# A change to a kernel

A Trainium2 kernel in raw Bass. Each change is traced through the code before it is run; then its result is given, and at the end why.

## The inputs

From the reference program:

~~~python
D_MODEL = 1024
BATCH = 1
SEQ = 256
DEPTH = 2
CTX_LEN = 256
GRID_W = 64
N_MIXERS = 4
Q_BLOCK = 128
ROPE_THETA = 10000.0
NORM_EPS = 1e-6
N_MOD = 9
D_FF = 2816
NEG_INF = -1e30
DA_QK_DIM = 64
DA_HEADS = D_MODEL // (2 * DA_QK_DIM)
DA_V_DIM = 2 * DA_QK_DIM
DA_QKV = 2 * DA_HEADS * 2 * DA_QK_DIM + DA_HEADS * DA_V_DIM
GA_HEAD_DIM = 128
GA_HEADS = D_MODEL // GA_HEAD_DIM
GA_KV_HEADS = 2
MLA_HEADS = 16
MLA_Q_RANK = 256
MLA_KV_RANK = 128
MLA_NOPE_DIM = 64
MLA_ROPE_DIM = 32
MLA_V_DIM = 64
SWA_HEAD_DIM = 64
SWA_HEADS = D_MODEL // SWA_HEAD_DIM
SWA_KV_HEADS = 2
WINDOW = 128
BAND = Q_BLOCK + 2 * WINDOW
ROPE_THETA_2 = 500000.0
ROPE_DIM = 16
DSA_HEADS = 8
DSA_HEAD_DIM = 64
DSA_NOPE_DIM = DSA_HEAD_DIM - ROPE_DIM
DSA_KV_RANK = 128
DSA_V_DIM = 64
IDX_HEADS = 4
IDX_DIM = 64
INDEX_TOPK = 256
SB_HEADS = 8
SB_HEAD_DIM = 64
ML_HEADS = 4
ML_HEAD_DIM = 128
ML_CHUNK = 64
ML_CONV = 4
N_BRANCHES = 3
BRANCH_WIDTH = 512
DSA_Q_WIDTH = DSA_HEADS * DSA_HEAD_DIM
def setup_inputs(seed=0):
    out = dict(first_inputs(seed))
    for name, value in second_inputs(seed + 1).items():
        if name != "x":
            out[name + "_2"] = value
    return out
def setup_inputs(seed=0):
    import zlib
    import numpy as np
    out = dict(_drawn_inputs(seed))
    spreads = {}
    factors = {'da_subln': 4.095,
     'ga_q_norm': 8.0,
     'ga_k_norm': 8.0,
     'dsa_kv_norm_w_2': 8.0,
     'ml_i_bias_2': 182.065,
     'ml_f_bias_2': 3.047,
     'ml_norm_w_2': 8.0,
     'norm_w_2': 4.714,
     'final_norm_w_2': 22.691}
    for name, (base, spread) in spreads.items():
        noise = np.random.default_rng([zlib.crc32(name.encode()), seed]).standard_normal(out[name].shape)
        drawn = base * np.exp(spread * noise) if base else spread * noise
        out[name] = __import__('jax').numpy.asarray(drawn.astype(out[name].dtype))
    for name, factor in factors.items():
        out[name] = (out[name] * factor).astype(out[name].dtype)
    return out
~~~

## The kernel

This version passes the check below. Parts that the changes do not touch are left out, as marked.

~~~python
from contextlib import ExitStack
import math
import numpy as np
import concourse.bass as bass
from concourse import mybir
F32 = mybir.dt.float32
F32R = mybir.dt.float32r
ACT = mybir.ActivationFunctionType
ALU = mybir.AluOpType
AX = mybir.AxisListType
P = 128
D = 1024
KC = D // P
S = 256
TT = 2 * S
DEPTH = 2
GRID_W = 64
N_MOD = 9
D_FF = 2816
FT = D_FF // P
# ... lines 21 to 36 left out
NW = 3
# ... lines 38 to 42 left out
FFN_SUBS = (0, 2, 3, 5)
FIRST = "apaapaaa"
FIRST_A, FIRST_P = FIRST.count("a"), FIRST.count("p")
ADA_IN = [[1] * FT, [1] * FT, [1] * 12 + [0] * 10, [0] * FT]
ADA_OUT = [[1] * 6 + [0] * 5, [1, 1] + [0] * 9, [0] * 11, [0] * 11]
ADA_JOBS = [(0, 2 * s) for s in range(FIRST_P, 12)] + [(sub, 2 * s) for sub in range(1, 6) for s in range(12)]
ADA_BY = [FIRST_A + sum(map(sum, ADA_IN[:f + 1])) + sum(map(sum, ADA_OUT[:f + 1])) for f in range(4)]
assert ADA_BY[-1] == len(ADA_JOBS)
OUT_BANK = [4, 5, 6, 7, 0, 1, 2, 3]
MADE_IN = [(0, 1, 2), (3, 4), (5,), ()]
# ... lines 53 to 84 left out
NCOLS = _n
TABS = dict(swap_pair=P, ident=P, ones=P)
# ... lines 87 to 89 left out
for _tabs in (TABS, HTABS):
    _n = 0
    for _name, _w in _tabs.items():
# ... lines 93 to 100 stand in the diff
    with ExitStack() as ctx:
        def sem(name):
            return ctx.enter_context(nc.semaphore(name))
# ... lines 104 to 106 left out
        def place(region, name, cols, dtype=F32):
            t = nc.alloc_sbuf_tensor_at(name, [P, cols], dtype, offset=at[region])
# ... lines 109 to 114 left out
        hT = place("fixed", "hT", KC * TT)
        cols = place("fixed", "cols", NCOLS + NCOLS % 2)
        tabs = place("fixed", "tabs", NTABS)
# ... lines 118 to 124 left out
        modC = place("fixed", "modC", 6 * 16)
        small = place("fixed", "small", 256)
        rstd = place("fixed", "rstd", TT)
# ... lines 128 to 136 left out
        yT = place("mixer", "yT", KC * TT)
        sq = place("mixer", "sq", KC * TT)
# ... lines 139 to 188 left out
        ps = [ctx.enter_context(nc.psum_tensor(f"ps{i}", [P, 512], F32)) for i in range(8)]
        bankA, bankV, bankN, bankM = ps[0:2], ps[2:4], ps[4], ps[5]
# ... lines 191 to 193 left out
        half_done = sem("half_done")
        part_done = sem("part_done")
        acc_ready = sem("acc_ready")
        acc_step = sem("acc_step")
        crow_ready = sem("crow_ready")
# ... lines 199 to 205 stand in the diff
        a_free = sem("a_free")
        v_free = sem("v_free")
# ... lines 208 to 210 left out
        gate_ready = sem("gate_ready")
        sq_ready = sem("sq_ready")
        ss_done = sem("ss_done")
        rstd_ready = sem("rstd_ready")
        t_ready = sem("t_ready")
        u_ready = sem("u_ready")
        ulo_ready = sem("ulo_ready")
        hhi_ready = sem("hhi_ready")
# ... lines 219 to 224 stand in the diff
        rope_ready = sem("rope_ready")
        hs_done = sem("hs_done")
# ... lines 227 to 248 left out
        def tab(name, a=0, b=None):
            n = TAB_AT[name]
            if name in TABS:
                return tabs[:, n + a:n + (TABS[name] if b is None else b)]
            return htabs[:, n + a:n + (HTABS[name] if b is None else b)]
# ... lines 254 to 273 left out
        DA_UNITS = [(h, qt, 0 if qt < 2 else S) for h in range(DA_HEADS) for qt in range(4)]
        GA_UNITS = [(h, qt, 0) for h in range(GA_HEADS) for qt in range(2)]
# ... lines 276 to 282 stand in the diff
                nonlocal n
                for _ in range(count):
                    if n >= NRING:
                        before = n - NRING
                        if KINDS[before] == "w":
                            sp.wait_ge(wlo_ready, 2 * NTH_OF_KIND[before])
                        elif KINDS[before] == "p":
                            sp.wait_ge(pmod_done, NTH_OF_KIND[before])
                        else:
                            sp.wait_ge(acc_ready, NTH_OF_KIND[before])
# ... lines 293 to 299 stand in the diff
            sp.dma_start(trig[:, :], trig_in[0]).then_inc(trig_ready, 16)
            load(FT + FT // 2 + ADA_BY[0] - FIRST_A + 16)
            sp.wait_ge(rope_ready, 16)
            sp.dma_start(trig[:, :], trig_in[1]).then_inc(trig_ready, 16)
            load(2 * (FT + FT // 2) + ADA_BY[2] - ADA_BY[0] + 10)
            sp.wait_ge(acc_ready, len(ADA_JOBS))
            sp.dma_start(htabs[:, :], htabs_in).then_inc(htabs_ready, 16)
            sp.wait_ge(rope_ready, 26)
            sp.dma_start(trig[:, :], trig_in[2]).then_inc(trig_ready, 16)
            load(FT + FT // 2 - 4 + 8)
            for lay in range(DEPTH):
# ... lines 311 to 317 stand in the diff
            assert n == NSLOTS
            sp.wait_ge(t_ready, T_READY_END)
            sp.dma_start(out, uT[:, 0:KC * S]).then_inc(out_done, 16)
            sp.wait_ge(out_done, 16)
        @block.tensor
# ... lines 323 to 329 stand in the diff
                mm(bank, hi, x_hi, start=first, stop=False)
                mm(bank, hi, x_lo, start=False, stop=False)
                return mm(bank, lo, x_hi, start=False, stop=last)
            def weights(h):
                pe.wait_ge(wlo_ready, h + 1)
            def bank_a():
                nonlocal a
                if a >= 2:
                    pe.wait_ge(a_free, a - 1)
# ... lines 339 to 346 left out
            def column(bank, T, xh, xl, stride, ready=None, seen=0, per=1):
                nonlocal H
                for k in range(KC):
                    if ready is not None:
                        pe.wait_ge(ready, seen - (KC - 1 - k) * per)
                    at_k = slice(k * stride, k * stride + T)
                    last = three(bank[:, 0:T], half_hi(H, k * P, (k + 1) * P), half_lo(H, k * P, (k + 1) * P),
# ... lines 354 to 359 stand in the diff
                for k in range(KC):
                    pe.wait_ge(ready, seen - (KC - 1 - k) * per)
                    at_k = slice(k * stride, k * stride + T)
                    for b in range(2):
                        last = three(banks[b][:, 0:T], half_hi(H + b, k * P, (k + 1) * P),
                                     half_lo(H + b, k * P, (k + 1) * P), xh[:, at_k], xl[:, at_k], k == 0, k == KC - 1)
                        if k == KC - 1:
                            last.then_inc(half_done, 1)
                H += 2
            def shifts(s):
                pe.wait_ge(w_ready[PE_SLOT[s] % NRING], 16 * (PE_SLOT[s] // NRING + 1))
                for t in range(2):
                    to = 2 * (2 * s + t)
# ... lines 373 to 377 left out
            def norm_term(c, T, ready, seen, src=sq, stride=TT):
                nonlocal norms
                if c == 0 and norms:
                    pe.wait_ge(rstd_ready, norms)
                pe.wait_ge(ready, seen + c + 1)
                last = mm(bankN[:, 0:T], tab("ones"), src[:, c * stride:c * stride + T],
                          start=c == 0, stop=c == KC - 1)
                if c == KC - 1:
                    last.then_inc(ss_done, 1)
                    norms += 1
            def norm_sum(T, ready, seen, src=sq, stride=TT):
                for c in range(KC):
                    norm_term(c, T, ready, seen, src, stride)
# ... lines 391 to 397 left out
            def ffn_out(T):
                nonlocal H, hids, y_seen
                def chunk(j, m):
                    h = (hids + j) % NH * TT
                    return three(ps[OUT_BANK[m]][:, 0:T], half_hi(H + j, m * P, (m + 1) * P),
                                 half_lo(H + j, m * P, (m + 1) * P), h_hi[:, h:h + T], h_lo[:, h:h + T],
                                 j == 0, j == FT - 1)
                for j in range(FT - NW):
                    weights(H + j)
                    pe.wait_ge(hlo_ready, hids + j + 1)
                    for m in range(KC):
                        if j == 0:
                            if OUT_BANK[m] == 4:
                                pe.wait_ge(rstd_ready, norms)
                            elif OUT_BANK[m] in (0, 1):
                                pe.wait_ge(a_free, a - 1 + OUT_BANK[m])
                            elif OUT_BANK[m] in (2, 3):
# ... lines 415 to 435 stand in the diff
                    weights(H)
                    column(bank_a(), T, xh, xl, stride)
            def values(toks, xh=u_hi, xl=u_lo, stride=TT, after=None):
                nonlocal H, parts
                for t in range(toks):
                    if t == 0:
                        weights(H)
                    bank = bank_a()[:, 0:256]
                    for k in range(KC):
# ... lines 445 to 451 left out
                        if t == toks - 1 and k % 4 == 3:
                            last.then_inc(half_done, 1)
# ... lines 454 to 459 left out
            def rotate(swap, src):
                nonlocal rots
                mm(bank_v()[:, 0:S], tab(swap), src, start=True, stop=True).then_inc(rot_done, 1)
# ... lines 463 to 498 left out
                blend(N - 1)
                units += N
# ... lines 501 to 513 stand in the diff
            for s in range(FIRST_P):
                shifts(s)
            for sub in range(6):
                T = S if sub == 5 else TT
                norm_sum(T, sq_ready, sq_seen)
                sq_seen += KC
                ulo_seen += KC * (T // S)
                if sub in FFN_SUBS:
# ... lines 522 to 525 left out
                first = a
                two_columns([bank_a(), bank_a()], S if sub == 4 else T, u_hi, u_lo, TT, ulo_ready, ulo_seen, T // S)
                if sub == 1:
                    project(14, TT)
                    for s in range(4):
                        def rope_tile(t, s=s):
                            m = 4 * s + t
                            pe.wait_ge(a_free, first + m + 1)
# ... lines 534 to 536 left out
                    pe.wait_ge(a_free, a)
# ... lines 538 to 551 left out
                    for h in range(DA_HEADS):
                        pe.wait_ge(o_free, ofree - DA_HEADS + h + 1)
                        if h >= 2:
                            pe.wait_ge(hr_ready, hss - 1)
                        mm(bankV[h % 2][:, 0:TT], tab("ones"), osq[:, h * TT:(h + 1) * TT],
# ... lines 557 to 563 stand in the diff
                    values(4)
                    for t in range(10):
                        w = S if t < 8 else TT
# ... lines 567 to 569 left out
                        pe.wait_ge(a_free, first + t + 1)
                        mm(ps[6 + t % 2][:, 0:w], tab("ones"), sq[:, n:n + w],
# ... lines 572 to 578 left out
                    pe.wait_ge(a_free, a)
                    specs = []
                    for h, qt, klo in GA_UNITS:
                        def scores(banks, h=h, qt=qt):
                            kv = GA_K + h // 4 * TT
                            return mm(banks[0][:, 0:TT], mix[:, GA_Q + h * S + qt * P:GA_Q + h * S + (qt + 1) * P],
                                      mix[:, kv:kv + TT], start=True, stop=True)
                        specs.append(dict(
                            scores=scores, kt=4, col=qt * P, first=qt == 0,
                            prob=lambda b, kt: mix[:, GA_PROB + b * 512 + kt * P:GA_PROB + b * 512 + (kt + 1) * P],
                            value=lambda kt, h=h: mix[:, GA_V_AT + kt * 256 + h // 4 * P:GA_V_AT + kt * 256 + (h // 4 + 1) * P],
# ... lines 590 to 596 stand in the diff
                ulo_seen += KC
                two_columns([bank_a(), bank_a()], S, uh2, ul2, S, ulo_ready, ulo_seen)
                project(1, S, uh2, ul2, S)
                weights(H)
                column(bank_v(), S, uh2, ul2, S)
                project(2 + 4 + 4 + 4 + 8, S, uh2, ul2, S)
                pe.wait_ge(a_free, a - 24)
                mm(ps[7][:, 0:S], tab("ones"), tile(zt, 0), start=True, stop=True).then_inc(hs_done, 1)
# ... lines 605 to 641 left out
                pe.wait_ge(a_free, a)
# ... lines 643 to 674 left out
                def sb_first(h):
                    n = 8 * lay + h
                    if n >= 2:
                        pe.wait_ge(b2["sp"], n - 1)
# ... lines 679 to 682 left out
                def sb_second(h):
# ... lines 684 to 687 left out
                    pe.wait_ge(b2["sp"], n + 1)
# ... lines 689 to 742 left out
                for g in range(BRANCHES):
                    for half in range(4):
# ... lines 745 to 747 left out
                        for t in range(2):
# ... lines 749 to 753 left out
                            last.then_inc(half_done if t else part_done, 1)
# ... lines 755 to 765 left out
        def _(act):
# ... lines 767 to 769 left out
            t_seen = h_seen = hid = mid = units = ofree = o_n = 0
# ... lines 771 to 779 left out
            def high():
                nonlocal K
                if K < HALVES:
                    n = HALF_SLOT[K]
                    act.wait_ge(w_ready[n % NRING], 16 * (n // NRING + 1))
                    f(half_hi(K, 0, HALF), ringed(n, K % 2 * HALF, (K % 2 + 1) * HALF), ACT.Copy).then_inc(whi_ready, 1)
                    K += 1
            def used():
                nonlocal H
                H += 1
                act.wait_ge(half_done, H)
                high()
            def squares(T, ready, seen, step_of, to=sq, src_stride=TT):
                for c in range(KC):
                    if ready is not None:
                        act.wait_ge(ready, seen + (c + 1) * step_of)
                    f(to[:, c * src_stride:c * src_stride + T], hT[:, c * src_stride:c * src_stride + T],
                      ACT.Square).then_inc(sq_ready, 1)
            def exp_ln_tables():
                nc.scalar.preload_act_table_set("natural_log_exp_and_others")
            def norm(T):
                nonlocal norms
                norms += 1
                act.wait_ge(ss_done, norms)
                rms_inverse(rstd[:, 0:T], bankN[:, 0:T], D).then_inc(rstd_ready, 1)
            def modulate(sub, T):
                nonlocal t_seen
                for c in range(KC):
                    for s in range(T // S):
                        t_seen += 1
                        act.wait_ge(t_ready, t_seen)
                        piece = slice(c * TT + s * S, c * TT + (s + 1) * S)
                        f(u_hi[:, piece], uT[:, piece], ACT.Identity,
                          bias=modt[:, sub * 48 + 2 * c + s:sub * 48 + 2 * c + s + 1]).then_inc(u_ready, 1)
            def ffn(T, nth):
                nonlocal a, v, hid
                nc.scalar.preload_act_table_set("silu_and_others")
                def hidden_high(j):
# ... lines 818 to 820 left out
                    f(h_hi[:, b:b + T], hidden[:, j * T:(j + 1) * T], ACT.Copy).then_inc(hhi_ready, 1)
                    hid += 1
                for j in range(FT):
                    used()
                    f(hidden[:, j * T:(j + 1) * T], bankA[a % 2][:, 0:T], ACT.Silu).then_inc(a_free, 1)
                    a += 1
                    if j == FT - 2:
# ... lines 828 to 831 left out
                for j in range(FT - NW):
                    used()
                    if j + NH < FT:
# ... lines 835 to 842 stand in the diff
                for m in range(count):
                    used()
                    evacuate(m, bankA[a % 2]).then_inc(a_free, 1)
                    a += 1
            def value_tiles(toks, evacuate):
                nonlocal a, parts
                for t in range(toks):
                    if t < toks - 1:
                        parts += 1
                        act.wait_ge(part_done, parts)
                    else:
                        used()
# ... lines 855 to 864 stand in the diff
                N = len(specs)
                def exponentials(u):
# ... lines 867 to 875 left out
                def turned(u):
# ... lines 877 to 880 left out
                    f(dst, src, ACT.Copy).then_inc(pt_ready, 1)
# ... lines 882 to 894 left out
                        output(u - 2)
                units += N
# ... lines 897 to 918 stand in the diff
                    tiles(16, lambda m, bank: f(qk[:, m * TT:(m + 1) * TT], bank[:, :], ACT.Copy))
                    for s in range(4):
                        value_tiles(4, lambda t, bank, s=s: f(
                            mix[:, DA_V_AT + t * D + s * 256:DA_V_AT + t * D + (s + 1) * 256], bank[:, 0:256], ACT.Copy))
# ... lines 923 to 935 left out
                    def head_high(h):
                        act.wait_ge(hn_ready, h + 1)
                        f(u_hi[:, h * TT:(h + 1) * TT], uT[:, h * TT:(h + 1) * TT], ACT.Copy).then_inc(ohi_ready, 1)
                    for h in range(DA_HEADS):
# ... lines 940 to 942 left out
                        b = (h % 2) * TT
                        rms_inverse(hr[:, b:b + TT], bankV[h % 2][:, :], DA_V).then_inc(hr_ready, 1)
# ... lines 945 to 951 stand in the diff
                        w = S if t < 8 else TT
                        n = t * S if t < 8 else GA_K + (t - 8) * TT
                        f(mix[:, n:n + w], bank[:, 0:w], ACT.Copy)
                        return f(sq[:, n:n + w], bank[:, 0:w], ACT.Square)
                    tiles(8, qk_tile)
                    tiles(2, lambda t, bank: qk_tile(t, bank, 8))
                    value_tiles(4, lambda t, bank: f(
                        mix[:, GA_V_AT + t * 256:GA_V_AT + (t + 1) * 256], bank[:, 0:256], ACT.Copy))
# ... lines 960 to 973 left out
                        specs.append(spec)
                    def head_out(h, bank):
# ... lines 976 to 988 stand in the diff
                else:
                    squares(S, h_ready, h_seen - KC, 1, sq2, S)
                norm(S)
                for c in range(KC):
                    t_seen += 1
                    act.wait_ge(t_ready, t_seen)
                    f(tile(uh2, c), tile(t2, c), ACT.Copy).then_inc(u_ready, 1)
# ... lines 996 to 1031 left out
                f(ckvn[:, :], ps[7][:, 0:2 * P], ACT.Copy).then_inc(b2["ckvt_ready"], 1)
# ... lines 1033 to 1040 left out
                for h in range(DSA_HEADS):
                    act.wait_ge(b2["qabs"], 8 * lay + h + 1)
                    f(tile(qabs, h), bankA[a % 2][:, 0:S], ACT.Copy).then_inc(a_free, 1)
# ... lines 1044 to 1053 left out
                def branch_high(j):
                    act.wait_ge(b2["br_ready"], 12 * lay + j + 1)
                    f(tile(br_hi, j), tile(zt, j), ACT.Copy).then_inc(b2["brhi_ready"], 1)
                for h in range(SB_HEADS + 1):
                    n = 8 * lay + h
                    if h < SB_HEADS:
                        act.wait_ge(b2["z_full"], n + 1)
                        if h >= 2:
                            act.wait_ge(b2["sp"], n - 1)
# ... lines 1063 to 1071 left out
                f(small[:, SM_LN + 40:SM_LN + 48], small[:, SM_GCOL + 8:SM_GCOL + 16], ACT.Exp,
                  scale=-1.0).then_inc(b2["mx"], 1)
                for h in range(ML_HEADS):
                    act.wait_ge(b2["mdist"], 4 * lay + h + 1)
                    f(sx(h % 2, 2), sx(h % 2, 0), ACT.Exp, scale=-1.0).then_inc(b2["mw"], 1)
# ... lines 1077 to 1082 left out
                for g in range(BRANCHES):
                    for half in range(4):
                        used()
                        if g == BRANCHES - 1:
                            for m in (2 * half, 2 * half + 1):
                                act.wait_ge(b2["mixed"], KC * lay + m + 1)
                                f(tile(uh2, m), tile(mixed, m), ACT.Copy).then_inc(b2["mixhi"], 1)
# ... lines 1090 to 1094 left out
            squares(S, v_free, v - KC, 1, sq2, S)
            norm(S)
            assert H == K == HALVES
        @block.vector
        def _(dve):
            ts, tt, stt = nc.vector.tensor_scalar, nc.vector.tensor_tensor, nc.vector.scalar_tensor_tensor
# ... lines 1101 to 1107 stand in the diff
                steps += 1
            def step(ins):
                mark(ins)
                dve.wait_ge(dve_step, steps)
            def scale(sub):
                lay, k = sub // 3, sub % 3
                g = (lay * 6 + 2 * k) * 16
                stt(modA[:, sub * 16:(sub + 1) * 16], modt[:, sub * 48 + 16:sub * 48 + 32], 1.0,
                    col("norm_g", g, 16), ALU.add, ALU.mult).then_inc(mod_ready, 1)
            def gate(sub):
                lay, k = sub // 3, sub % 3
                g = (lay * 6 + 2 * k + 1) * 16
                stt(modC[:, sub * 16:(sub + 1) * 16], modt[:, sub * 48 + 32:sub * 48 + 48], 1.0 if k == 1 else 0.5,
                    col("norm_g", g, 16), ALU.mult, ALU.mult).then_inc(gate_ready, 1)
            def ada_half():
# ... lines 1123 to 1126 left out
                to = sub * 48 + 2 * (tile0 + t)
                bias = (sub // 3 * 72 + sub % 3 * 24 + tile0 + t) * 2
                for c in range(2):
                    if t == 1:
                        dve.wait_ge(acc_step, 3 * adas + 1 + c)
                    elif adas and c == 0:
                        dve.wait_ge(acc_step, 3 * adas)
                    elif adas:
                        dve.wait_ge(acc_ready, adas)
# ... lines 1136 to 1138 left out
                    last.then_inc(acc_ready if (t, c) == (1, 1) else acc_step, 1)
                ada_halves += 1
                adas += t
            def low():
                nonlocal K
                if K < HALVES:
                    dve.wait_ge(whi_ready, K + 1)
                    tt(half_lo(K, 0, HALF), ringed(HALF_SLOT[K], K % 2 * HALF, (K % 2 + 1) * HALF),
                       half_hi(K, 0, HALF).bitcast(F32), ALU.subtract).then_inc(wlo_ready, 1)
                    K += 1
            def pre(sub, T):
# ... lines 1150 to 1152 left out
                dve.wait_ge(rstd_ready, norms)
                def low_part(j):
# ... lines 1155 to 1158 left out
                    stt(u_lo[:, piece], uT[:, piece], shift, u_hi[:, piece].bitcast(F32),
                        ALU.add, ALU.subtract).then_inc(ulo_ready, 1)
                behind = 3
                pieces = KC * (T // S)
                for j in range(pieces):
                    c, s = divmod(j, T // S)
                    if j >= behind:
                        low_part(j - behind)
                    n = c * TT + s * S
                    k = sub * 16 + 2 * c + s
# ... lines 1169 to 1204 stand in the diff
                    dve.wait_ge(hhi_ready, hids + 1)
                    tt(h_lo[:, b:b + T], hidden[:, j * T:(j + 1) * T], h_hi[:, b:b + T].bitcast(F32),
                       ALU.subtract).then_inc(hlo_ready, 1)
                    hids += 1
                for j in range(FT):
                    for _ in range(ADA_IN[nth][j]):
                        ada_half()
                    low()
# ... lines 1213 to 1215 left out
                    dve.wait_ge(a_free, a + 1)
                    dve.wait_ge(half_done, H + 2)
                    h = hidden[:, j * T:(j + 1) * T]
                    tt(h, bankV[v % 2][:, 0:T], h, ALU.mult).then_inc(v_free, 1)
                    a, v, H = a + 1, v + 1, H + 2
                    for _ in range(ADA_IN[nth][j]):
                        ada_half()
                    low()
                for j in range(FT - NW):
                    if j % 2:
                        for _ in range(2 * ADA_OUT[nth][j // 2]):
                            ada_half()
# ... lines 1228 to 1254 stand in the diff
                dve.wait_ge(rot_done, rots)
                tt(scratch, bankV[v % 2][:, 0:S], sin, ALU.mult).then_inc(v_free, 1)
                v += 1
                step(tt(x, x, cos, ALU.mult))
                dve.wait_ge(v_free, v)
                tt(x, x, scratch, ALU.add).then_inc(rope_ready, 1)
            def head_norm(x, gain, r):
                nonlocal hns
                hns += 1
                dve.wait_ge(hr_ready, hns)
                stt(x, x, gain, r, ALU.mult, ALU.mult).then_inc(hn_ready, 1)
            def softmax_units(specs, ni, scale, mix_lambda=False):
                nonlocal units
                N = len(specs)
                def maxima(u):
# ... lines 1270 to 1284 left out
                    ts(small[:, k + 2:k + 2 + ni], peak, -scale, None, ALU.mult).then_inc(max_ready, 1)
                def probabilities(u):
# ... lines 1287 to 1290 left out
                    if mix_lambda:
                        mark(ts(p[0], p[0], small[:, k + 6:k + 7], None, ALU.mult))
                        step(ts(small[:, k + 7:k + 8], small[:, k + 7:k + 8], small[:, SM_NLAM:SM_NLAM + 1], None, ALU.mult))
                        stt(p[0], p[1], small[:, k + 7:k + 8], p[0], ALU.mult, ALU.add).then_inc(p_ready, 1)
                    else:
                        ts(p[0], p[0], small[:, k + 6:k + 7], None, ALU.mult).then_inc(p_ready, 1)
                maxima(0)
                for u in range(N):
                    if u + 1 < N:
# ... lines 1300 to 1306 stand in the diff
            for s in range(2 * FIRST_A):
                ada_half()
            dve.wait_ge(acc_ready, FIRST_A)
            dve.wait_ge(acc_step, 3 * FIRST_A)
            scale(0)
            dve.wait_ge(act_step, 1)
            mark(ts(small[:, SM_SUBG:SM_SUBG + 1], col("subln"), 1.0 - LAMBDA_INIT, None, ALU.mult))
            stt(small[:, SM_NLAM:SM_NLAM + 1], small[:, SM_LAM + 1:SM_LAM + 2], LAMBDA_INIT,
# ... lines 1315 to 1325 stand in the diff
                    lows(16)
                    dve.wait_ge(trig_ready, 16)
                    for s in range(4):
                        for t in range(4):
                            if t == 3:
                                lows(2)
# ... lines 1332 to 1334 left out
                    a, parts = a + 32, parts + 12
# ... lines 1336 to 1344 left out
                    def head_low(h):
                        nonlocal o_n
                        o_n += 1
                        dve.wait_ge(ohi_ready, o_n)
                        b = slice(h * TT, (h + 1) * TT)
                        tt(u_lo[:, b], uT[:, b], u_hi[:, b].bitcast(F32), ALU.subtract).then_inc(olo_ready, 1)
                    for h in range(DA_HEADS):
                        head_norm(uT[:, h * TT:(h + 1) * TT], small[:, SM_SUBG:SM_SUBG + 1],
                                  hr[:, (h % 2) * TT:(h % 2 + 1) * TT])
# ... lines 1354 to 1361 stand in the diff
                    for t in range(10):
                        w = S if t < 8 else TT
# ... lines 1364 to 1371 left out
                    specs = [(lambda b, i: ps[2 * b][:, :], None,
                              lambda b: [mix[:, GA_PROB + b * 512:GA_PROB + (b + 1) * 512]]) for _ in GA_UNITS]
                    softmax_units(specs, 1, GA_HD ** -0.5)
                    for h in range(GA_HEADS):
# ... lines 1376 to 1384 stand in the diff
            for lay in range(DEPTH):
                norms += 1
                if lay == 0:
                    ones = mlv[:, :].rearrange("p (g e) -> p g e", e=129)[:, :, 128:129]
                    mark(nc.vector.memset(ones, 1.0))
                gaps = pad[:, 0:8 * PADW].rearrange("p (m w) -> p m w", w=PADW)
                mark(nc.vector.memset(gaps[:, :, 0:4], 0.0))
                dve.wait_ge(rstd_ready, norms)
                behind = 2
                for c in range(KC + behind):
                    if c < KC:
                        stt(tile(t2, c), tile(hT, c), col("norm2", lay * KC + c),
                            rstd[:, 0:S], ALU.mult, ALU.mult).then_inc(t_ready, 1)
# ... lines 1398 to 1404 left out
                dve.wait_ge(half_done, H + 1)
                gate = bankV[v % 2]
# ... lines 1407 to 1412 left out
                ts(rows(6), gate_rows("ml_f"), gate_bias("ml_f"), None, ALU.add).then_inc(v_free, 1)
# ... lines 1414 to 1431 left out
                tt(rows(4), rows(5), rows(3),
                   ALU.add).then_inc(b2["gates_ready"], 1)
                dve.wait_ge(b2["iwT_done"], lay + 1)
                step(nc.vector.tensor_copy(iwn[:, :], ps[6][:, 16:24]))
                for qt in range(2):
                    w = P * (qt + 1)
                    sc = score[:, qt * S:qt * S + w]
                    for h in range(IDX_HEADS):
                        dve.wait_ge(b2["idx_done"], 8 * lay + 4 * qt + h + 1)
                        dst = sc if h == 0 else tile(tmp, h % 2, 0, w)
                        ts(dst, bankV[v % 2][:, 0:w], 0.0, iwn[:, qt * 4 + h:qt * 4 + h + 1], ALU.max,
                           ALU.mult).then_inc(v_free, 1)
# ... lines 1444 to 1484 left out
                for j in range(4):
                    dve.wait_ge(b2["o_pair"], 12 * lay + j + 1)
                    tt(tile(zt, j), bankV[j % 2][:, 0:S], tile(zt, j), ALU.mult).then_inc(b2["br_ready"], 1)
# ... lines 1488 to 1592 left out
                for g in range(BRANCHES):
                    for m in range(KC):
# ... lines 1595 to 1600 left out
                        gate = tile(merge, g * KC + m)
                        to = tile(mixed, m)
# ... lines 1603 to 1638 left out
class Stream:
# ... lines 1640 to 1642 left out
    def slot(self, *tiles):
        at = 0
        for w, c0, c1 in tiles:
            k, width = w.shape[0] // P, c1 - c0
            to = self.a[self.n, :, at:at + k * width].reshape(P, k, width)
# ... lines 1648 to 1662 left out
    def ada(sub, part=range(12)):
# ... lines 1664 to 1710 left out
        for k, to in GATE_ROWS.items():
# ... lines 1712 to 1726 left out
def pack_columns(z):
# ... lines 1728 to 1737 left out
    parts = dict(cond=pair, ada_b=twice(z["ada_b"]), norm_g=twice(z["norm_g"]), lam=lam,
# ... lines 1739 to 1781 left out
def kernel(**inputs):
# ... lines 1783 to 1793 left out
    tabs, htabs, trig = tables()
# ... lines 1795 to 1804 left out
~~~

## The check

Each version is built for the chip and then run in the instruction-level simulator with its race detector on. The run must end, and the outputs must be finite and agree with the reference within bounds. A version can fail by a data race, a semaphore race, a deadlock, NaN or inf, wrong values, a read of memory that it has not written, or a refusal by the build. The simulator fills memory that was never written with NaN and refuses most reads of bytes that still belong to an earlier tile.

## Change 1, to the kernel above

~~~diff
--- before.py
+++ after.py
@@ -93,8 +93,8 @@
         TAB_AT[_name] = _n
         _n += _w
 NTABS, NHTABS = sum(TABS.values()), sum(HTABS.values())
-T_READY_1 = 5 * 2 * 2 * KC + 2 * KC
-T_READY_END = T_READY_1 + KC * (DEPTH + 1)
+T_READY_END = 5 * 2 * KC + KC + KC * (DEPTH + 1)
+ADDED = KC - 3
 GATE_ROWS = dict(idx_w=0, ml_i=32, ml_f=64)
 SM_UNIT, SM_NLAM, SM_SUBG, SM_LAM, SM_GCOL, SM_TOP, SM_LN = 0, 60, 61, 62, 64, 80, 96
 def program(nc, wk, x_in, cols_in, crow_in, tabs_in, htabs_in, trig_in, uk_in, uv_in, out):
@@ -199,7 +199,8 @@
         condb_ready = sem("condb_ready")
         x_ready = sem("x_ready")
         pmod_done = sem("pmod_done")
-        const_ready = sem("const_ready")
+        cols_ready = sem("cols_ready")
+        tabs_ready = sem("tabs_ready")
         htabs_ready = sem("htabs_ready")
         trig_ready = sem("trig_ready")
         uw_ready = sem("uw_ready")
@@ -219,6 +220,9 @@
         hlo_ready = sem("hlo_ready")
         y_done = sem("y_done")
         ysq_ready = sem("ysq_ready")
+        ysum_ready = sem("ysum_ready")
+        ysum_step = sem("ysum_step")
+        yr_ready = sem("yr_ready")
         y_copied = sem("y_copied")
         h_ready = sem("h_ready")
         rot_done = sem("rot_done")
@@ -276,7 +280,7 @@
         block = ctx.enter_context(nc.Block())
         @block.sync
         def _(sp):
-            sp.dma_start(cols[:, 0:NCOLS], cols_in).then_inc(const_ready, 16)
+            sp.dma_start(cols[:, 0:NCOLS], cols_in).then_inc(cols_ready, 16)
             sp.dma_start(condb[:, :], crow_in).then_inc(crow_ready, 16)
             n = 0
             def load(count):
@@ -293,7 +297,7 @@
                     sp.dma_start(ringed(n, 0, SLOT), wk[n * P:(n + 1) * P, :]).then_inc(w_ready[n % NRING], 16)
                     n += 1
             load(2)
-            sp.dma_start(tabs[:, :], tabs_in).then_inc(const_ready, 16)
+            sp.dma_start(tabs[:, :], tabs_in).then_inc(tabs_ready, 16)
             load(2)
             sp.dma_start(hT[:, :], x_in).then_inc(x_ready, 16)
             load(len(FIRST) - 4 + NRING)
@@ -311,7 +315,7 @@
                 if lay:
                     sp.wait_ge(b2["o_pair"], 12 * lay - 8)
                 else:
-                    sp.wait_ge(h_ready, 5 * 2 * KC + KC)
+                    sp.wait_ge(h_ready, 6 * KC)
                 sp.dma_start(wuk[:, :], uk_in[lay]).then_inc(uw_ready, 16)
                 sp.dma_start(wuv[:, :], uv_in[lay]).then_inc(uw_ready, 16)
                 load(47 if lay == 0 else 39)
@@ -323,7 +327,7 @@
         def _(pe):
             mm = nc.tensor.matmul
             H = a = v = parts = norms = 0
-            sq_seen = ulo_seen = y_seen = h_seen = 0
+            sq_seen = ulo_seen = y_seen = h_seen = y_sums = 0
             rots = hss = units = ofree = hids = 0
             o_seen = 0
             def three(bank, hi, lo, x_hi, x_lo, first, last):
@@ -354,6 +358,21 @@
                                  xh[:, at_k], xl[:, at_k], k == 0, k == KC - 1)
                 last.then_inc(half_done, 1)
                 H += 1
+            def y_sums_early(T, each, seen):
+                nonlocal y_sums
+                pe.wait_ge(rstd_ready, norms)
+                y_sums += 1
+                pe.wait_ge(ysum_ready, y_sums)
+                mm(bankN[:, 0:T], tab("ones"), sq[:, 0:T], start=True, stop=False)
+                pe.wait_ge(each, seen + ADDED + 1)
+                mm(bankN[:, 0:T], tab("ones"), sq[:, ADDED * TT:ADDED * TT + T], start=False, stop=False)
+            def y_sums_late(T, each, seen):
+                nonlocal norms
+                for c in range(ADDED + 1, KC):
+                    pe.wait_ge(each, seen + c + 1)
+                    last = mm(bankN[:, 0:T], tab("ones"), sq[:, c * TT:c * TT + T], start=False, stop=c == KC - 1)
+                last.then_inc(ss_done, 1)
+                norms += 1
             def two_columns(banks, T, xh, xl, stride, ready, seen, per=1):
                 nonlocal H
                 weights(H + 1)
@@ -415,21 +434,24 @@
                                 pe.wait_ge(v_free, v - 3 + OUT_BANK[m])
                         last = chunk(j, m)
                     last.then_inc(half_done, 1)
-                weights(H + FT - 1)
-                pe.wait_ge(hlo_ready, hids + FT)
-                for m in range(KC):
-                    for j in range(FT - NW, FT):
-                        last = chunk(j, m)
-                        if m == KC - 1:
-                            last.then_inc(half_done, 1)
-                    if m < KC - 1:
+                tail = [(m, j) for m in range(KC) for j in range(FT - NW, FT)]
+                tail.sort(key=lambda mj: (max(mj[0], 2), mj[1] == FT - 1, mj[0], mj[1]))
+                weights(H + FT - 2)
+                pe.wait_ge(hlo_ready, hids + FT - 1)
+                for n, (m, j) in enumerate(tail):
+                    if tail.index((0, FT - 1)) == n:
+                        weights(H + FT - 1)
+                        pe.wait_ge(hlo_ready, hids + FT)
+                    if (m, j) == (KC - 1, FT - NW):
+                        y_sums_early(T, ysq_ready, y_seen)
+                    last = chunk(j, m)
+                    if m == KC - 1:
+                        last.then_inc(half_done, 1)
+                    elif j == FT - 1:
                         last.then_inc(y_done, 1)
-                    if m >= 2:
-                        norm_term(m - 2, T, ysq_ready, y_seen)
                 H += FT
                 hids += FT
-                for c in range(KC - 2, KC):
-                    norm_term(c, T, ysq_ready, y_seen)
+                y_sums_late(T, ysq_ready, y_seen)
                 y_seen += KC
             def project(tiles, T, xh=u_hi, xl=u_lo, stride=TT):
                 for m in range(tiles):
@@ -501,13 +523,17 @@
             def project_out(T):
                 nonlocal o_seen
                 o_seen += KC
+                first = a
                 for m in range(KC):
                     weights(H)
+                    if m == KC - 1:
+                        y_sums_early(T, a_free, first)
                     if m:
                         column(bank_a(), T, u_hi, u_lo, TT)
                     else:
                         column(bank_a(), T, u_hi, u_lo, TT, olo_ready, o_seen)
-            pe.wait_ge(const_ready, 32)
+                y_sums_late(T, a_free, first)
+            pe.wait_ge(tabs_ready, 16)
             pe.wait_ge(dve_step, 1)
             mm(ps[7][:, 0:2], tab("ones"), small[:, 0:2], start=True, stop=True).then_inc(lam_sum, 1)
             pe.wait_ge(cond_ready, 1)
@@ -557,7 +583,6 @@
                            start=True, stop=True).then_inc(hs_done, 1)
                         hss += 1
                     project_out(TT)
-                    norm_sum(TT, a_free, a - KC)
                 else:
                     project(6, S)
                     project(2, TT)
@@ -590,7 +615,6 @@
                             pt=lambda b, kt: mix[:, GA_PT + b * 512 + kt * P:GA_PT + b * 512 + (kt + 1) * P]))
                     softmax_units(specs)
                     project_out(S)
-                    norm_sum(S, a_free, a - KC)
             for lay in range(DEPTH):
                 norm_sum(S, sq_ready, sq_seen, src=sq2, stride=S)
                 sq_seen += KC
@@ -835,8 +859,11 @@
                         hidden_high(j + NH)
                 v += FT
                 for m in range(KC):
-                    act.wait_ge(y_copied, nth * KC + m + 1)
-                    f(sq[:, m * TT:m * TT + T], yT[:, m * TT:m * TT + T], ACT.Square).then_inc(ysq_ready, 1)
+                    if m < KC - 1:
+                        act.wait_ge(y_done, nth * (KC - 1) + m + 1)
+                    else:
+                        act.wait_ge(half_done, H + NW)
+                    f(sq[:, m * TT:m * TT + T], ps[OUT_BANK[m]][:, 0:T], ACT.Square).then_inc(ysq_ready, 1)
                 used()
             def tiles(count, evacuate):
                 nonlocal a
@@ -855,10 +882,14 @@
                         used()
                     evacuate(t, bankA[a % 2]).then_inc(a_free, 1)
                     a += 1
-            def y_tiles(T):
+            def y_tiles(sub, T):
                 def one(m, bank):
-                    f(yT[:, m * TT:m * TT + T], bank[:, 0:T], ACT.Copy)
+                    for s in range(T // S):
+                        k = sub * 16 + 2 * m + s
+                        f(yT[:, m * TT + s * S:m * TT + (s + 1) * S], bank[:, s * S:(s + 1) * S], ACT.Copy,
+                          scale=modC[:, k:k + 1])
                     return f(sq[:, m * TT:m * TT + T], bank[:, 0:T], ACT.Square)
+                act.wait_ge(gate_ready, sub + 1)
                 tiles(KC, one)
             def softmax_units(specs, ni, scale, heads_out):
                 nonlocal units, ofree
@@ -897,22 +928,23 @@
             nc.scalar.preload_act_table_set("silu_and_others")
             act.wait_ge(crow_ready, 16)
             f(condb[:, :], condb[:, :], ACT.Silu).then_inc(condb_ready, 1)
-            act.wait_ge(const_ready, 32)
+            act.wait_ge(cols_ready, 16)
             f(cond[:, :], col("cond", 0, 2 * KC), ACT.Silu).then_inc(cond_ready, 1)
             act.wait_ge(x_ready, 16)
             for sub in range(6):
                 T = S if sub == 5 else TT
-                squares(T, h_ready if sub else None, h_seen - KC * (TT // S), TT // S)
+                squares(T, h_ready if sub else None, h_seen - KC, 1)
                 if sub == 0:
                     exp_ln_tables()
                     act.wait_ge(lam_sum, 1)
                     f(small[:, SM_LAM:SM_LAM + 2], ps[7][:, 0:2], ACT.Exp).then_inc(act_step, 1)
                     steps += 1
+                    high()
+                    high()
                 norm(T)
+                modulate(sub, T)
                 if sub == 0:
-                    for _ in range(NW):
-                        high()
-                modulate(sub, T)
+                    high()
                 if sub in FFN_SUBS:
                     ffn(T, FFN_SUBS.index(sub))
                 elif sub == 1:
@@ -945,7 +977,7 @@
                         if h:
                             head_high(h - 1)
                     head_high(DA_HEADS - 1)
-                    y_tiles(TT)
+                    y_tiles(sub, TT)
                 else:
                     def qk_tile(t, bank, first=0):
                         t += first
@@ -976,13 +1008,12 @@
                         f(u_hi[:, h * TT:h * TT + S], bank[:, 0:S], ACT.Copy)
                         return f(uT[:, h * TT:h * TT + S], bank[:, 0:S], ACT.Copy)
                     softmax_units(specs, 1, GA_HD ** -0.5, head_out)
-                    y_tiles(S)
-                norm(T)
+                    y_tiles(sub, S)
+                norm(S if sub >= 4 else TT)
                 if sub in FFN_SUBS:
                     for _ in range(NW - 1):
                         used()
-                t_seen += KC * (T // S)
-                h_seen += KC * (T // S)
+                h_seen += KC
             for lay in range(DEPTH):
                 if lay:
                     squares(S, v_free, v - KC, 1, sq2, S)
@@ -1101,7 +1132,7 @@
             H = K = a = v = parts = 0
             steps = norms = 0
             t_n = u_n = rots = hns = units = hids = 0
-            adas = ada_halves = o_n = 0
+            adas = ada_halves = o_n = yrs = y_adds = y_n = 0
             def mark(ins):
                 nonlocal steps
                 ins.then_inc(dve_step, 1)
@@ -1169,36 +1200,38 @@
                     stt(uT[:, n:n + S], hT[:, n:n + S], modA[:, k:k + 1], rstd[:, s * S:(s + 1) * S],
                         ALU.mult, ALU.mult).then_inc(t_ready, 1)
                     t_n += 1
-                    if sub == 0 and j in (4, 7, 10):
-                        low()
                 for j in range(pieces - behind, pieces):
                     low_part(j)
                 u_n += pieces
             def post(sub, T):
-                nonlocal norms, t_n
+                nonlocal norms, yrs
                 norms += 1
                 dve.wait_ge(rstd_ready, norms)
-                dve.wait_ge(gate_ready, sub + 1)
-                pieces = [(c, s) for c in range(KC) for s in range(T // S)]
-                behind = 2
-                for j in range(len(pieces) + behind):
-                    if j < len(pieces):
-                        c, s = pieces[j]
-                        n = c * TT + s * S
-                        k = sub * 16 + 2 * c + s
-                        stt(yT[:, n:n + S], yT[:, n:n + S], modC[:, k:k + 1], rstd[:, s * S:(s + 1) * S],
-                            ALU.mult, ALU.mult).then_inc(t_ready, 1)
-                    if j >= behind:
-                        c, s = pieces[j - behind]
-                        n = c * TT + s * S
-                        to = c * S if sub == 5 else n
-                        dve.wait_ge(t_ready, t_n + j - behind + 1)
-                        if sub == 5:
-                            dve.wait_ge(h_ready, 5 * 2 * KC + (c // 2 + 1 if c else 0))
-                        tt(hT[:, to:to + S], hT[:, n:n + S], yT[:, n:n + S], ALU.add).then_inc(h_ready, 1)
-                t_n += len(pieces)
+                for c in range(KC + 1):
+                    if c < KC:
+                        n = c * TT
+                        tt(yT[:, n:n + T], yT[:, n:n + T], rstd[:, 0:T], ALU.mult).then_inc(yr_ready, 1)
+                        yrs += 1
+                    if c:
+                        n = (c - 1) * TT
+                        to = (c - 1) * S if sub == 5 else n
+                        dve.wait_ge(yr_ready, yrs - (c < KC))
+                        if sub == 5 and c > 1:
+                            dve.wait_ge(h_ready, 5 * KC + (c - 1) // 2 + 1)
+                        tt(hT[:, to:to + T], hT[:, n:n + T], yT[:, n:n + T], ALU.add).then_inc(h_ready, 1)
+            def add_squares(m, T):
+                nonlocal y_adds
+                if 1 <= m < ADDED:
+                    if m > 1:
+                        dve.wait_ge(ysum_step, y_adds)
+                    last = tt(sq[:, 0:T], sq[:, 0:T], sq[:, m * TT:m * TT + T], ALU.add)
+                    if m == ADDED - 1:
+                        last.then_inc(ysum_ready, 1)
+                    else:
+                        last.then_inc(ysum_step, 1)
+                        y_adds += 1
             def ffn(T, nth):
-                nonlocal H, a, v, hids
+                nonlocal H, a, v, hids, y_n
                 def hidden_low(j):
                     nonlocal hids
                     b = hids % NH * TT
@@ -1228,27 +1261,38 @@
                     low()
                     if j + NH < FT:
                         hidden_low(j + NH)
-                if ADA_BY[nth] > (ADA_BY[nth - 1] if nth else FIRST_A):
-                    dve.wait_ge(acc_ready, adas)
-                    dve.wait_ge(acc_step, 3 * adas)
-                for sub in MADE_IN[nth]:
-                    if sub:
-                        scale(sub)
-                    gate(sub)
+                    if MADE_IN[nth] and j == FT - NW - 1:
+                        dve.wait_ge(acc_ready, adas)
+                        dve.wait_ge(acc_step, 3 * adas)
+                        for sub in MADE_IN[nth]:
+                            if sub:
+                                scale(sub)
+                            gate(sub)
+                        dve.wait_ge(gate_ready, MADE_IN[nth][-1] + 1)
                 H += FT
                 for m in range(KC):
-                    if m < KC - 1:
-                        dve.wait_ge(y_done, nth * (KC - 1) + m + 1)
-                    else:
-                        dve.wait_ge(half_done, H)
-                    nc.vector.tensor_copy(yT[:, m * TT:m * TT + T], ps[OUT_BANK[m]][:, 0:T]).then_inc(y_copied, 1)
-                dve.wait_ge(y_copied, (nth + 1) * KC)
+                    dve.wait_ge(ysq_ready, nth * KC + m + 1)
+                    for s in range(T // S):
+                        k = FFN_SUBS[nth] * 16 + 2 * m + s
+                        n = m * TT + s * S
+                        ts(yT[:, n:n + S], ps[OUT_BANK[m]][:, s * S:(s + 1) * S], modC[:, k:k + 1], None,
+                           ALU.mult).then_inc(y_copied, 1)
+                        y_n += 1
+                    add_squares(m, T)
+                dve.wait_ge(y_copied, y_n)
                 low()
             def lows(n):
                 nonlocal H, a
                 for _ in range(n):
                     low()
                 H += n
+            def y_lows(T):
+                nonlocal a
+                for m in range(KC):
+                    lows(1)
+                    dve.wait_ge(a_free, a + 1)
+                    a += 1
+                    add_squares(m, T)
             def rope(x, cos, sin, scratch):
                 nonlocal v, rots
                 rots += 1
@@ -1300,7 +1344,7 @@
                         maxima(u + 1)
                     probabilities(u)
                 units += N
-            dve.wait_ge(const_ready, 32)
+            dve.wait_ge(cols_ready, 16)
             tt(small[:, 0:2], col("lam", 0, 2), col("lam", 2, 2), ALU.mult).then_inc(dve_step, 1)
             steps += 1
             dve.wait_ge(condb_ready, 1)
@@ -1315,11 +1359,15 @@
                 small[:, SM_LAM:SM_LAM + 1], ALU.subtract, ALU.subtract).then_inc(lam_ready, 1)
             dve.wait_ge(pmod_done, FIRST_P)
             mark(tt(modt[:, 0:4 * FIRST_P], bankM[:, 0:4 * FIRST_P], col("ada_b", 0, 4 * FIRST_P), ALU.add))
+            low()
+            low()
             dve.wait_ge(dve_step, steps)
             dve.wait_ge(x_ready, 16)
             for sub in range(6):
                 T = S if sub == 5 else TT
                 pre(sub, T)
+                if sub == 0:
+                    low()
                 if sub in FFN_SUBS:
                     ffn(T, FFN_SUBS.index(sub))
                 elif sub == 1:
@@ -1354,8 +1402,7 @@
                         if h:
                             head_low(h - 1)
                     head_low(DA_HEADS - 1)
-                    lows(8)
-                    a += 8
+                    y_lows(TT)
                 else:
                     lows(8 + 2 + 2)
                     dve.wait_ge(trig_ready, 32)
@@ -1376,9 +1423,9 @@
                         dve.wait_ge(o_free, DA_HEADS + h + 1)
                         b = slice(h * TT, h * TT + S)
                         tt(u_lo[:, b], uT[:, b], u_hi[:, b].bitcast(F32), ALU.subtract).then_inc(olo_ready, 1)
-                    lows(8)
-                    a, parts = a + 14 + 8, parts + 3
-                post(sub, T)
+                    a, parts = a + 14, parts + 3
+                    y_lows(S)
+                post(sub, S if sub >= 4 else TT)
                 if sub in FFN_SUBS:
                     for _ in range(NW - 1):
                         low()
~~~

### Trace

1. Hunks in order.
- Constants: `T_READY_END` recomputed, `T_READY_1` dropped, `ADDED = KC - 3` = 5.
- Semaphores: `const_ready` splits into `cols_ready` and `tabs_ready`; `ysum_ready`, `ysum_step`, `yr_ready` are new.
- SP: two loads retargeted; the layer-0 wait becomes `h_ready` 6*KC = 48.
- PE: `y_sums_early`/`y_sums_late` write bankN (ps[4]) from `sq`; the `ffn_out` tail is reordered; `project_out` absorbs the norm sum; two `norm_sum` calls go.
- ACT: the FFN squares read PSUM directly; `y_tiles` scales by `modC`; startup `high()` calls move; `norm` width and `h_seen` change.
- DVE: startup lows move; `post` becomes two `tensor_tensor` ops per chunk; `add_squares` and `y_lows` are new; the FFN copy multiplies by `modC`; the gates are made inside the output loop.

2. Counts. `t_ready` now rises only in `pre` and in the later norms. Subs 0 to 4 give 16 each (80), sub 5 gives 8, so 88 = `5 * 2 * KC + KC`; three later norms of 8 give 112, the new constant. ACT drops its post-side `t_seen +=`, which matches. `h_ready` rises 8 per sub, 48 in all. `h_seen += KC` and `squares(..., h_seen - KC, 1)` agree: sub 1 waits for 1..8.

3. Startup. Who reads `cols` and `tabs`? ACT's `col("cond"...)` and DVE's `col("lam"...)` follow `cols_ready` 16; PE's `tab("ones")` follows `tabs_ready` 16. Each semaphore has one DMA, so 16 means landed, as the Trainium skill's DMA page requires.

DVE's two early lows need `whi_ready` 1 and 2. ACT issues those highs after `lam_sum`, before `norm`. `lam_sum` needs only `tabs_ready` and `dve_step` 1, and DVE raised the latter at once. The highs need the first weight slot, behind the eight FIRST slots; any reuse there depends on adas or pmods that DVE and PE finish without those lows. PE's `two_columns` first asks `weights(H + 1)`, `wlo_ready` 2: both lows are in place. The third high follows `modulate`, the third low follows `pre(0)`; `pre` needs only `modulate`. No cycle.

4. FFN tail order. Sorting by `(max(m,2), j==FT-1, m, j)` gives (0,19),(0,20),(1,19),(1,20),(2,19),(2,20),(0,21),(1,21),(2,21),(3,19)... and finally (7,19),(7,20),(7,21). `weights(H + FT - 2)` covers j=20 and `hlo_ready` hids+21 covers j=20; the j=21 waits come at n=6, the first use. `y_done` rises for m=0,1,2,...,6 in that order, seven per FFN, matching `nth * (KC - 1) + m + 1`. `half_done` still rises three times, at m=7, for halves 19, 20, 21 in turn. ACT waits `H + NW`, which is the third.

5. bankN is ps[4] and `OUT_BANK[0]` is 4. Can `y_sums_early` overwrite y chunk 0 before it is read? PE waits `ysum_ready`, raised by DVE's add at m=4. Before it, in program order, DVE ran the `ts` of m=0, itself behind `ysq_ready` 1, so ACT's square of ps[4] is also past. The Trainium skill's PSUM page states that VectorE's queue is strict FIFO, and its VectorE page that a held next op waits for the pipe. The FIFO alone is not a completion claim; but an increment is fired on completion of a later instruction on that one pipe. No overlap of ps[4] is left.

6. Do ACT and DVE meet on a bank? DVE reads bank m only after `ysq_ready` nth*8+m+1, fired by ACT's read of that bank. PE writes bank m last before `y_done` m+1 (or all three `half_done`). So three accessors are chained per bank. What keeps PE off banks 1, 2 and 3 (m=5..7) until DVE has copied them? The next PE writes follow the next `norm_sum`, which waits `sq_ready`, from `squares`, from `h_ready`, from `post`, behind `dve.wait_ge(y_copied, y_n)`. Closed.

7. The sum. DVE's m=1 reads chunks 0 and 1 with `ysq_ready` 2 (or `a_free`) met and raises `ysum_step`; m=2 waits for y_adds 1, m=3 for 2, m=4 for 3 and raises `ysum_ready`. The next sub starts at y_adds 3, ends at 6. Chunk 0 then holds 0+1+2+3+4. PE adds chunk 0 (start), chunk 5 after `seen + 6`, then 6 and 7, the latter with stop. All eight are counted once. bankN's reader at the previous norm is covered by `rstd_ready, norms`.

8. Can the early sum at (7,19) hang? It needs squares of m=0..5, whose `y_done` PE has already raised, and DVE adds up to 4. DVE's earlier gate block waits only on its own `acc_ready`/`acc_step`. ACT needs nothing from DVE there. It ends.

9. Gates. The block sits at j=18. ada halves run at odd j to 17, and `ADA_OUT` is nonzero only at indices 0..5, so all are issued; the waits cover their completion. nth 0 makes gates 0..2, nth 1 makes 3,4, nth 2 makes 5. The FFN subs 0,2,3,5 each read a finished gate. ACT's `y_tiles` waits `gate_ready` 2 and 5. Index `sub*16 + 2*m + s` tops at 95 of 96. `ACT.Copy` with a `[P,1]` scale is within ACTIVATE's stated operands (ScalarE page); the `ts` has one PSUM tensor input, legal.

10. Mixers. DVE's `a` is advanced by 32 in sub 1 (16 tiles, 16 value tiles) and 14 in sub 4 before `y_lows`, so `a_free, a + 1` names output tile 0. PE's `first = a` gives the same base. Low m needs ACT's high, which precedes evacuation m; PE leads with three halves. Before column 7 PE needs low 4 and add 4, which depend on tiles 0..4, and then tile 5, already issued. No cycle.

11. `post`. At c=1 `yrs` is 2 and the wait is 1; at c=8 the wait is 8. Each add follows its product. Sub 5 packs chunk i into columns i*S; even i lands on source chunk i/2. For i=2 (c=3) the wait is 40+2, so chunk 1 is consumed; i=6 waits for 44, chunk 3. i=1 waits 41, satisfied. Sub 4 now updates only S columns; sub 5 and later read only the first S of each chunk. `norm(S)` there reads only the S columns of bankN that were summed.

12. Values: (y·gate)·rstd equals the old (y·gate·rstd), with rstd still from unscaled y squares. `yT` is complete for `post`: `y_copied, y_n` in FFNs, `rstd_ready` behind `y_tiles` in mixers. Next-sub squares overwrite `sq` only after `h_ready`, behind `ss_done`.

13. Hidden lines might still name `T_READY_1` or `y_copied`; the printed lines show no remaining use. The riskiest access is the reuse of ps[4] for the sum, closed by `pe.wait_ge(ysum_ready, y_sums)`. No fault was found; the forecast is that the version passes.

Verdict before the run: it passes the check (chance of passing: 85 in 100).

### Result

The version passed the check. It also gave the right result on a Trainium2 chip.

## Why change 1 passed

A near version deadlocked:

~~~text
DeadlockException: Deadlock detected!
simulate(): machine quiescent with 59 timeline(s) still parked — deadlock:
  core 0 I-139: parked on SemWait { wait: SyncWait { sync_type: semaphore, id: 108, ant_name: Some("acc_ready"), wait_mode: sem_ge_imm, wait_value: Some(7), wait_reg: None }, receive_overhead_ns: 0 }
  core 0 I-16048: parked on SemWait { wait: SyncWait { sync_type: semaphore, id: 128, ant_name: Some("t_ready"), wait_mode: sem_ge_imm, wait_value: Some(12), wait_reg: None }, receive_overhead_ns: 8 }
[cut]
~~~

From that version to this one:

~~~diff
--- before.py
+++ after.py
@@ -1201,6 +1201,4 @@
                         ALU.mult, ALU.mult).then_inc(t_ready, 1)
                     t_n += 1
-                    if sub == 0 and j in (0, 1, 10):
-                        low()
                 for j in range(pieces - behind, pieces):
                     low_part(j)
@@ -1362,4 +1360,6 @@
             dve.wait_ge(pmod_done, FIRST_P)
             mark(tt(modt[:, 0:4 * FIRST_P], bankM[:, 0:4 * FIRST_P], col("ada_b", 0, 4 * FIRST_P), ALU.add))
+            low()
+            low()
             dve.wait_ge(dve_step, steps)
             dve.wait_ge(x_ready, 16)
@@ -1367,4 +1367,6 @@
                 T = S if sub == 5 else TT
                 pre(sub, T)
+                if sub == 0:
+                    low()
                 if sub in FFN_SUBS:
                     ffn(T, FFN_SUBS.index(sub))
~~~

The startup handshake is the place where it could most easily have broken. ACT now issues two `high()` calls before `norm(T)` and the third only after `modulate(sub, T)`. That `modulate` waits for `t_ready` 1 to 16, which DVE raises inside `pre(0)`. DVE's third `low()` waits for `whi_ready` 3. The line that keeps it right is `if sub == 0: low()` after `pre(sub, T)`: all 16 pieces are issued before DVE asks for the third high.

The near version had a `low()` inside `pre` at j = 10. By then j = 0 to 10 had raised `t_ready` 11 times. DVE waited for a high that ACT issues after `modulate`, and ACT waited for piece 12. The message's `t_ready` wait is 12, exactly this point. The `acc_ready` 7 wait is likely the SP weight loader, downstream: `FIRST` holds six "a" jobs, and the seventh is made in `ffn`, after `pre`.

The kernel before the change could keep lows at j = 4, 7 and 10 because all `NW` = 3 highs preceded `modulate`. The rule, from the code and confirmed by the message: neither in-order stream may wait for an increment that the other issues only after a wait for something that comes later in the first stream.

The trace in hindsight. Step 3 decided it: "the third low follows `pre(0)`". Its words "`pre` needs only `modulate`" are false: `pre` also waits `rstd_ready`, and `modulate` in turn needs `pre`'s `t_ready`. Its placing of the first weight slot behind the FIRST slots rests on left-out lines.

Step 8, "waits only on its own `acc_ready`/`acc_step`": the block also waits `gate_ready`.

Step 9, "tops at 95": sub 5 has T = S, so s = 0 and the top is 5*16 + 14 = 94.

Step 13, "the printed lines show no remaining use": `y_copied` is still incremented and waited on by DVE.

The pass settles in the simulator step 5's reuse of ps[4] and step 13's doubt about hidden names; the chip run gave the right result.

To carry over. When a change moves one side of a two-engine handshake across a loop in which those engines already wait on each other piece by piece, count the increments issued before each moved wait and check that the other engine can reach its matching increment with only those.
